# A change to a kernel

A Trainium2 kernel in raw Bass. Each change is traced through the code before it is run; then its result is given, and at the end why.

## The inputs

From the reference program:

~~~python
D_MODEL = 2048
BATCH = 1
SEQ = 512
DEPTH = 1
GLA_HEADS = 4
GLA_KEY_WIDTH = D_MODEL // 2
GLA_VAL_WIDTH = D_MODEL
GLA_DK = GLA_KEY_WIDTH // GLA_HEADS
GLA_DV = GLA_VAL_WIDTH // GLA_HEADS
GLA_GATE_RANK = 16
GLA_GATE_NORMALIZER = 16.0
GLA_CHUNK = 64
CONV_CHANNELS = D_MODEL
CONV_KERNEL = 31
PEER_HEADS = 8
PEER_N_KEYS = 128
PEER_N_EXPERTS = PEER_N_KEYS * PEER_N_KEYS
PEER_DKEY = 256
PEER_HALF = PEER_DKEY // 2
PEER_TOPK = 16
PEER_TOKEN_BLOCK = 128
EPS = 1e-6
IN_SIZES = (GLA_KEY_WIDTH, GLA_KEY_WIDTH, GLA_VAL_WIDTH, GLA_VAL_WIDTH,
            GLA_GATE_RANK, GLA_GATE_RANK, 2 * CONV_CHANNELS, D_MODEL, D_MODEL)
IN_WIDTH = 2 * GLA_KEY_WIDTH + 2 * GLA_VAL_WIDTH + 2 * GLA_GATE_RANK + 2 * CONV_CHANNELS + 2 * D_MODEL
kernel_name = "hybrid_gla_conformer_peer_encoder"
_drawn_inputs = setup_inputs
def setup_inputs(seed: int = 0) -> dict:
    key = jax.random.key(seed)
    ks = jax.random.split(key, 24)
    L, D = DEPTH, D_MODEL
    def nrm(k, shape, scale):
        return jax.random.normal(k, shape, jnp.float32) * scale
    return {
        "x": nrm(ks[0], (BATCH, SEQ, D), 1.0),
        "norm1_g": 1.0 + nrm(ks[1], (L, D), 0.02),
        "w_in": nrm(ks[2], (L, D, IN_WIDTH), D ** -0.5),
        "gla_gk_fwd_w": nrm(ks[3], (L, GLA_GATE_RANK, GLA_KEY_WIDTH), GLA_GATE_RANK ** -0.5),
        "gla_gk_fwd_b": nrm(ks[4], (L, GLA_KEY_WIDTH), 0.1),
        "gla_gk_bwd_w": nrm(ks[5], (L, GLA_GATE_RANK, GLA_KEY_WIDTH), GLA_GATE_RANK ** -0.5),
        "gla_gk_bwd_b": nrm(ks[6], (L, GLA_KEY_WIDTH), 0.1),
        "gla_onorm_g": 1.0 + nrm(ks[7], (L, GLA_HEADS, GLA_DV), 0.02),
        "gla_w_o": nrm(ks[8], (L, GLA_VAL_WIDTH, D), GLA_VAL_WIDTH ** -0.5),
        "conv_w": nrm(ks[9], (L, CONV_KERNEL, CONV_CHANNELS), CONV_KERNEL ** -0.5),
        "conv_b": nrm(ks[10], (L, CONV_CHANNELS), 0.01),
        "conv_ln_g": 1.0 + nrm(ks[11], (L, CONV_CHANNELS), 0.02),
        "conv_ln_b": nrm(ks[12], (L, CONV_CHANNELS), 0.01),
        "conv_w_pw2": nrm(ks[13], (L, CONV_CHANNELS, D), CONV_CHANNELS ** -0.5),
        "w_out": nrm(ks[14], (L, D, D), D ** -0.5),
        "norm2_g": 1.0 + nrm(ks[15], (L, D), 0.02),
        "peer_w_q": nrm(ks[16], (L, D, PEER_HEADS * PEER_DKEY), D ** -0.5),
        "peer_keys": nrm(ks[17], (L, PEER_HEADS, 2, PEER_N_KEYS, PEER_HALF), PEER_HALF ** -0.5),
        "peer_u": nrm(ks[18], (L, PEER_N_EXPERTS, D), D ** -0.5),
        "peer_v": nrm(ks[19], (L, PEER_N_EXPERTS, D), PEER_HEADS ** -0.5),
        "final_norm_g": 1.0 + nrm(ks[20], (D,), 0.02),
    }
def setup_inputs(seed=0):
    import zlib
    import numpy as np
    out = dict(_drawn_inputs(seed))
    spreads = {}
    factors = {'gla_gk_fwd_b': 3.084,
     'gla_gk_bwd_b': 3.06,
     'gla_onorm_g': 46.358,
     'conv_b': 4.042,
     'conv_ln_g': 40.974,
     'conv_ln_b': 80.518,
     'final_norm_g': 23.715,
     'norm2_g': 15.858}
    for name, (base, spread) in spreads.items():
        noise = np.random.default_rng([zlib.crc32(name.encode()), seed]).standard_normal(out[name].shape)
        drawn = base * np.exp(spread * noise) if base else spread * noise
        out[name] = __import__('jax').numpy.asarray(drawn.astype(out[name].dtype))
    for name, factor in factors.items():
        out[name] = (out[name] * factor).astype(out[name].dtype)
    return out
~~~

## The kernel

This version passes the check below. Parts that the changes do not touch are left out, as marked.

~~~python
import concourse.bass as bass
from concourse import mybir
from contextlib import ExitStack
import numpy as np
P = 128
F32 = mybir.dt.float32
U32 = mybir.dt.uint32
I32 = mybir.dt.int32
ALU = mybir.AluOpType
ACT = mybir.ActivationFunctionType
AX = mybir.AxisListType
D = 2048
T = 512
KT = D // P
NB = T // P
HEADS = 4
DK = 256
DV = 512
MT = DK // P
RANK = 16
TAPS = 31
PAD = TAPS // 2
EPS = 1e-6
PH = 8
NK = 128
TOP = 16
REF = P // 2
CLAMP = 16.0 * 80.0
LOW = -3.0e38
WQ, WK, WOG, WGLU, WGATE, WGA, WGB = 0, 8, 16, 32, 48, 64, 80
OV, OOG, OGK = 2048, 4096, 6144
R_N1, R_CB, R_LG, R_LB, R_CW = 0, 1, 2, 3, 4
R_GK = R_CW + TAPS
R_N2 = R_GK + 1
R_ON = R_N2 + 1
ROWS = R_ON + 1
T1 = T - P
T2 = T - 2 * P
NB2 = NB - 2
GL = P + PAD
KEEP = P - PAD
TN = T1 - PAD
TILE = 2048
RING = 4
QUART = KT // 4
HEAD_TILES = 8
SB_GLU0 = HEADS * HEAD_TILES
SB_OG0 = SB_GLU0 + 32
SB_MA0 = SB_OG0 + 16
SB_MB0 = SB_MA0 + 32
SB_OUT0 = SB_MB0 + 32
# ... lines 52 to 62 stand in the diff
SB_MB2 = SB_MA2 + 32
SB_OUT2 = SB_MB2 + 32
SB_WQ2 = SB_OUT2 + 16
UNITS = NB * PH
# ... lines 67 to 83 stand in the diff
FIND_AT = 6
PAIR_UNIT = 2 * PH - 3
FIRST_OF_PAIR, SECOND_OF_PAIR = (0, 3, 6), (7, 12, 13)
EARLY = {0: 3, 1: 4, 2: 5, 3: 6}
BEHIND_HEAD = {1: 2, 2: 4, 3: 5}
M2_AT, M2_EVERY = P + 4, 5
X2_AT = P + 46
RES2_AT = (P + 85, P + 89, P + 93, P + 97)
NORM2_AT = P + 98
QUERY2_AT = P + 109
SUMS_FROM = P + 106
COPY_AT = 11
CLOSE_AT, LAST_CLOSE_AT = 0, 1
PARTS_AT = (1, 2, 4, 5, 7, 8, 9, 10)
EXP_AT = 11
GATE_OUT_AT = 12
SCORES_AT = 13
SUMS_AT, ROOTS_AT, SCALE_AT = 9, 12, 14
QUERY_FROM, QUERY_STEP = 4, 4
class Chain:
    def __init__(self, eng, sem):
        self.eng, self.sem, self.n = eng, sem, 0
    def enter(self):
        self.start = self.n
    def leave(self):
        self.wait()
        self.eng.sem_inc(self.sem, self.start - self.n)
        self.n = self.start
    def mark(self, ins):
        self.n += 1
        ins.then_inc(self.sem, 1)
    def wait(self, but=0):
        self.eng.wait_ge(self.sem, self.n - but)
    def step(self, ins):
        self.mark(ins)
        self.wait()
def hold(eng, sem, value, passed):
    eng.wait_ge(sem, value)
    eng.sem_inc(passed, 1)
def hybrid_block(nc, x, x_t, col_rows, w_in, w_v, w_ga, w_gb, w_gk, gk_f_w, gk_b_w, w_o, w_oq, w_pw2, w_pwq, w_out, norm2_g, w_q,
                 keys, uv_tab, final_g, out):
    def piece(w, at):
        return w[bass.ds(at, 1)].rearrange("a p f -> p (a f)")
    ctx = ExitStack()
    with ctx:
        def sb(name, shape, dt=F32):
            return ctx.enter_context(nc.sbuf_tensor(name, shape, dt))
        def sem(name):
            return ctx.enter_context(nc.semaphore(name))
        def view(t, off, *shape):
            n = 1
            for s in shape:
                n *= s
            a = t[:, off:off + n]
            if len(shape) == 2:
                a = a.rearrange("p (a b) -> p a b", b=shape[1])
            elif len(shape) == 3:
                a = a.rearrange("p (a b c) -> p a b c", b=shape[1], c=shape[2])
# ... lines 142 to 146 left out
        RU, MG = YB, YB + 2 * SLOTS * D
        SG = MG + 4096
        arena_c = sb("arena_c", [P, SG + 1932])
        wring = sb("wring", [P, RING * TILE])
# ... lines 151 to 158 left out
        hT = view(arena_h, 0, KT, T)
# ... lines 160 to 215 left out
        sgb1 = view(arena_c, MG, KT, P)
        mgT1 = hT[:, :, 0:P]
# ... lines 218 to 220 left out
        mgT2 = hT[:, :, 0:T2]
# ... lines 222 to 225 left out
        junk_h = hT[:, :, 0:P]
# ... lines 227 to 294 left out
        ps = [ctx.enter_context(nc.psum_tensor(f"bank{n}", [P, 512], F32)) for n in range(8)]
# ... lines 296 to 339 left out
        pair = {}
        for name in ("glu0", "m0", "glu1", "ma1", "mb1", "m2"):
            pair[name] = dict(gate=sem(name + "_gate"), sig=sem(name + "_sig"), val=sem(name + "_val"),
# ... lines 343 to 346 left out
        og0 = dict(mm=sem("og0_mm"), sig=sem("og0_sig"), used=sem("og0_used"))
        og1 = dict(mm=sem("og1_mm"), sig=sem("og1_sig"), used=sem("og1_used"))
# ... lines 349 to 390 left out
        fin_ms = sem("fin_ms")
        fin_root = sem("fin_root")
        fin_y = sem("fin_y")
        fin_y_act = sem("fin_y_act")
        fin_last = sem("fin_last")
        fin_gain = sem("fin_gain")
        out_done = sem("out_done")
        block = ctx.enter_context(nc.Block())
        x_d = x[0].rearrange("(b p) d -> b p d", p=P)
        out_d = out[0].rearrange("(b p) d -> b p d", p=P)
        def block_of(a, b):
            return a[:, :, bass.ds(b * P, P)]
        def by_tile(a):
            return a.rearrange("p (k j) -> p k j", j=P)
        def slot_all(n):
            return wring[:, (n % RING) * TILE:(n % RING + 1) * TILE]
        def w_tile(n):
            return view(wring, (n % RING) * TILE, KT, P)
        def w_quart(n):
            return view(wring, (n % RING) * TILE, QUART, 512)
        def reached(m, first, count):
            at = m * NB * NB + first
            return reach[:, at:at + (count - 1) * (NB + 1) + 1:NB + 1, :]
        def reach_flat(m, first, count):
            at = m * NB * NB + first
            return reach[:, at:at + count, :].rearrange("p b t -> p (b t)")
        @block.sync
        def _(sp):
            sp.dma_start(cols[:], col_rows).then_inc(cols_in, 16)
            sp.dma_start(wgk, w_gk).then_inc(wgk_in, 16)
            for c in range(4):
                sp.dma_start(hT[:, 4 * c:4 * c + 4, :], x_t[:, 4 * c:4 * c + 4, :]).then_inc(x_in[c], 16)
            def load(n, i, per, src):
                hold(sp, w_used, i * per + (n + 1), sp_passed)
                sp.dma_start(slot_all(n), src).then_inc(w_in_slot[n % RING], 16)
            def loads(n, i, per, w, at, count):
                for m in range(count):
                    load(n + m, i, per, piece(w, at + m))
            with sp.Fori(0, HEADS) as h:
                loads(0, h, HEAD_TILES, w_in, h * 2 + WQ, 2)
                loads(2, h, HEAD_TILES, w_in, h * 2 + WK, 2)
                loads(4, h, HEAD_TILES, w_v, h * 4, 4)
            def pair_loads(first, w_gate, o_gate, w_val, o_val):
                with sp.Fori(0, KT // 2) as i:
                    loads(first, i, 4, w_gate, i * 2 + o_gate, 2)
                    loads(first + 2, i, 4, w_val, i * 2 + o_val, 2)
            def row_loads(first, w, o):
                with sp.Fori(0, KT // 4) as i:
                    loads(first, i, 4, w, i * 4 + o, 4)
            pair_loads(SB_GLU0, w_in, WGATE, w_in, WGLU)
            row_loads(SB_OG0, w_in, WOG)
            def group_loads(first, w_gate, w_val):
                with sp.Fori(0, KT // 4) as i:
                    loads(first, i, 8, w_gate, i * 4, 4)
                    loads(first + 4, i, 8, w_val, i * 4, 4)
            group_loads(SB_MA0, w_ga, w_oq)
            group_loads(SB_MB0, w_gb, w_pwq)
            row_loads(SB_OUT0, w_out, 0)
# ... lines 449 to 460 stand in the diff
                for a in range(2):
                    loads(SB_MA1 + 4 * a, j, 12, w_in, j * 4 + (WGA + 2 * a), 2)
                    loads(SB_MA1 + 4 * a + 2, j, 12, w_o, j * 4 + 2 * a, 2)
                loads(SB_MA1 + 8, j, 12, w_in, j * 2 + (WGATE + 10), 2)
                loads(SB_MA1 + 10, j, 12, w_in, j * 2 + (WGLU + 10), 2)
# ... lines 466 to 472 stand in the diff
            pair_loads(SB_MA2, w_in, WGA, w_o, 0)
            pair_loads(SB_MB2, w_in, WGB, w_pw2, 0)
            row_loads(SB_OUT2, w_out, 0)
            row_loads(SB_WQ2, w_q, 0)
            for b in range(NB - 1):
                sp.wait_ge(fin_y, b + 1)
                sp.dma_start(out_d[b], y_ready[b]).then_inc(out_done, 16)
            def last_half(half):
                return slice(half * (D // 2), (half + 1) * (D // 2))
            sp.wait_ge(fin_y, NB)
            sp.dma_start(out_d[NB - 1][:, last_half(0)], y_last[:, last_half(0)]).then_inc(out_done, 16)
            sp.wait_ge(fin_y_act, 2)
            sp.dma_start(out_d[NB - 1][:, last_half(1)], y_last[:, last_half(1)]).then_inc(out_done, 16)
            sp.wait_ge(out_done, 16 * (NB + 1))
        @block.gpsimd
        def _(pool):
            G = nc.gpsimd
            G.memset(ident[:], 0.0).then_inc(const_step, 1)
            pool.wait_ge(const_step, 1)
            G.affine_select(out=ident[:], in_=ident[:], compare_op=ALU.not_equal, fill=1.0, base=0,
                            pattern=[[-1, P]], channel_multiplier=1).then_inc(consts, 1)
            G.memset(ones_d, 1.0 / D).then_inc(consts, 1)
            G.memset(later, 1.0).then_inc(const_step, 1)
            pool.wait_ge(const_step, 2)
            G.affine_select(out=later, in_=later, compare_op=ALU.is_ge, fill=0.0, base=-1,
                            pattern=[[-1, P]], channel_multiplier=1).then_inc(consts, 1)
            G.memset(reset, 1.0).then_inc(const_step, 1)
            pool.wait_ge(const_step, 3)
            G.memset(reset.rearrange("p (c t) -> p c t", t=P)[:, :, 0:1], 0.0).then_inc(consts, 1)
            G.iota(iota_i, pattern=[[1, TOP]], base=0, channel_multiplier=0).then_inc(const_step, 1)
            pool.wait_ge(const_step, 4)
            G.tensor_copy(iota16[:], iota_i).then_inc(consts, 1)
            for U in range(2 * PH):
                pool.wait_ge(idx_ready, U + 1)
                for k in range(TOP):
                    n = U * TOP + k
                    at = bass.IndirectOffsetOnAxis(ap=idx_cur[:, U % 2, k:k + 1], axis=0)
                    pool.wait_ge(row_used, n + 1)
                    if n in BEHIND_HEAD:
                        pool.wait_ge(s_ev, 2 * (BEHIND_HEAD[n] + 1))
                    pool.indirect_dma_start(out=slot_of(n), out_offset=None, in_=uv_tab, in_offset=at)\
                        .then_inc(landed(n)[0], 16)
            def pair_gathers(idx_sem, idx, idx_first, first):
                with pool.Fori(0, PH // 2) as i:
                    for m in range(2):
                        hold(pool, idx_sem, i * 2 + (idx_first + m + 1), pool_passed)
                        for k in range(TOP):
                            n = m * TOP + k
                            at = bass.IndirectOffsetOnAxis(ap=idx[:, m, k:k + 1], axis=0)
                            hold(pool, uv_used, i * 2 * TOP + (first + n + 1), pool_passed)
                            s = n % SLOTS
                            pool.indirect_dma_start(out=uv_row[s], out_offset=None, in_=uv_tab, in_offset=at)\
                                .then_inc(uv_ready[s], 16)
            pair_gathers(idx_ready, idx_cur, 2 * PH, 0)
            pair_gathers(idx2_ready, idx_cur2, 0, PH * TOP)
        @block.scalar
        def _(act):
            A = nc.scalar.activation
            for c in range(4):
                act.wait_ge(x_in[c], 16)
                for m in range(2):
                    two_of = slice(4 * c + 2 * m, 4 * c + 2 * m + 2)
                    A(sq_x[:, two_of, :], hT[:, two_of, :], ACT.Square).then_inc(n1_sq, 1)
# ... lines 536 to 570 left out
            def two(bank, w):
                return ps[bank][:, 0:2 * w].rearrange("p (m t) -> p m t", t=w)
            def gates0(name, dst, w, base=0):
                p = pair[name]
                with act.Fori(0, KT // 4) as i:
                    for m in range(2):
                        act.wait_ge(p["gate"], i * 2 + (base + m + 1))
                        act.wait_ge(p["use"], i * 2 + (base + m + 1))
                        A(dst[:, m], two(4 + 2 * m, w), ACT.Sigmoid).then_inc(p["sig"], 1)
# ... lines 580 to 582 left out
            def og0_silu(n):
                act.wait_ge(og0["mm"], n + 1)
                A(ps[n][:, 0:2 * P], ps[n][:, 0:2 * P], ACT.Silu).then_inc(og0["sig"], 1)
            def group_gate0(n):
                p = pair["m0"]
                act.wait_ge(p["gate"], n + 1)
                act.wait_ge(p["use"], n + 1)
                A(sigm0[:, n % 2, :], ps[4 + 2 * (n % 2)][:], ACT.Sigmoid).then_inc(p["sig"], 1)
# ... lines 591 to 606 left out
            act.wait_ge(pair["m0"]["use"], 2 + 4)
# ... lines 608 to 622 left out
                    dst = h2T2[:, :, (b - 2) * P:(b - 1) * P] if b >= 2 else block_of(h2T, b)
                    A(dst[:, 4 * g:4 * g + 4, :],
                      ps[n % 8][:].rearrange("p (k t) -> p k t", t=P), ACT.Copy).then_inc(n2_ev, 1)
            def queries_out(hg, m, nb, qh):
                for c in range(2):
                    act.wait_ge(pq_mm, hg * 2 + (c + 1))
                    A(qh[:, c, 0:nb * P], ps[4 * m + c][:, 0:nb * P], ACT.Copy).then_inc(pq_ev, 1)
            def scores_out(hg, m, nb, scores, scale=1.0):
                for c in range(2):
                    act.wait_ge(s_mm, hg * 2 + (c + 1))
                    A(scores(c), ps[4 * m + 2 + c][:, 0:nb * NK].rearrange("p (b n) -> p b n", n=NK),
                      ACT.Copy, scale=scale).then_inc(s_ev, 1)
            def exponentials(first, count, w):
                act.wait_ge(sm_in, first + count)
                A(w["ee"], w["ee"], ACT.Exp).then_inc(sm_exp, count)
            act.wait_ge(out0["free"], 2 + 4)
            norm2_sum(0, junk0)
            norm2_root(0)
            def expert(U, k, dots=dotted, ahead=0):
                one = slice(k, k + 1)
                act.wait_ge(dots, U * TOP + (k + 1 + ahead))
                A(act_g[:, one], act_u[:, one], ACT.Gelu).then_inc(act_done, 1)
                act.wait_ge(act_done, U * TOP + (k + 1))
                A(act_w[:, one], act_g[:, one], ACT.Copy, scale=gate_all[:, bass.ds(U, 1), k]).then_inc(w_ready, 1)
            for h in range(PH):
                if h == 0:
                    act.wait_ge(n2_h, 1)
                queries_out(h, h % 2, 1, qh0)
                scores_out(h, h % 2, 1, lambda c: s_0[:, c, h:h + 1, :], small[:, 44:45])
                if h == 1:
                    exponentials(0, 1, work_00)
                for n, head in EARLY.items():
                    if h == head + 1:
                        expert(0, n)
            exponentials(1, PH - 1, work_0)
            def glu1_gates(j):
                p = pair["glu1"]
                for m in range(2):
                    act.wait_ge(p["gate"], 2 * j + m + 1)
                    act.wait_ge(p["use"], 2 * j + m + 1)
                    A(sig1[:, m, 0:TN], ps[m][:, 0:TN], ACT.Sigmoid).then_inc(p["sig"], 1)
            def first_taps(j):
                act.wait_ge(pair["glu1"]["use"], 2 * j + 4)
                for m in range(2):
                    t = 2 * j + m
                    A(cv[:, t, P:T], upad1[:, m, 0:T1], ACT.Identity, bias=cols[:, t, R_CB:R_CB + 1],
                      scale=cols[:, t, R_CW:R_CW + 1]).then_inc(tap1, 1)
            def og1_silu(j, s):
                for m in range(2):
                    act.wait_ge(og1["mm"], 4 * j + 2 * s + m + 1)
                    bank = ps[4 + 2 * s + m][:, 0:T1]
                    A(bank, bank, ACT.Silu).then_inc(og1["sig"], 1)
            def ma1_gates(q):
                p = pair["ma1"]
                act.wait_ge(p["gate"], q + 1)
                act.wait_ge(p["use"], q + 2)
                A(sigm1, two(6 - 2 * (q % 2), P), ACT.Sigmoid).then_inc(p["sig"], 1)
# ... lines 680 to 686 stand in the diff
                act.wait_ge(p["use"], n + 2)
                A(sigm2, two(4 + 2 * (n % 2), T2), ACT.Sigmoid).then_inc(p["sig"], 1)
            def beside(s):
                for j in range(8):
                    r = s - TURN_AT[j]
                    if r == -1:
                        glu1_gates(j)
                    if r == 0:
                        first_taps(j)
                    og_at = OG_AT if j else OG_AT_FIRST
# ... lines 697 to 703 stand in the diff
                    act.wait_ge(pair["ma1"]["use"], 2 + 8)
# ... lines 705 to 720 stand in the diff
                    for t in range(KT):
                        act.wait_ge(ln1["scaled"], t // 4 + 1)
                        ln_out(ln1, t, P, 2 * P)
                if 0 <= s - SILU2_AT < 8:
                    for t in range(2 * (s - SILU2_AT), 2 * (s - SILU2_AT) + 2):
                        act.wait_ge(ln1["scaled"], 4 + t // 2 + 1)
                        ln_out(ln1, t, 2 * P, T)
                if s == PW_AT + 9:
                    act.wait_ge(pair["mb1"]["use"], 2 + 8)
                    act.dma_start(gbc2, norm2_g.broadcast_to([P, D])).then_inc(gbc_in, 16)
                if s == NORM1_AT:
                    act.wait_ge(out1["free"], 2 + 4)
                    norm2_sum(1, junk_h)
                if s == NORM1_AT + 1:
                    norm2_root(1)
                if s == NORM1_AT + 3:
                    norm2_out(1)
                if 0 <= s - QUERY1_AT < 2 * PH and (s - QUERY1_AT) % 2 == 0:
                    h = (s - QUERY1_AT) // 2
                    queries_out(PH + h, h % 2, 1, qh1)
                    scores_out(PH + h, h % 2, 1, lambda c: s_1[:, c, h:h + 1, :])
                U, k = s // TOP, s % TOP
                if U == PAIR_UNIT:
                    for n, (start, exp_at, close) in enumerate((FIRST_OF_PAIR, SECOND_OF_PAIR)):
                        if k == exp_at:
                            exponentials(U + 1 + n, 1, work_1)
                elif U >= PH - 1 and U != PAIR_UNIT + 1 and k == EXP_AT:
                    exponentials(U + 1, 1, work_1 if U + 1 < 2 * PH else work_2)
                if 0 <= s + 1 - M2_AT < 16 * M2_EVERY and (s + 1 - M2_AT) % M2_EVERY == 0:
                    gates2((s + 1 - M2_AT) // M2_EVERY)
                if s == X2_AT:
                    act.wait_ge(pair["m2"]["use"], 2 + 8)
                    for b in range(2, NB):
                        act.dma_start(block_of(x2, b), by_tile(x_d[b])).then_inc(x_in[b], 16)
                if s == NORM2_AT:
                    act.wait_ge(out2["free"], 4 + 8)
                    act.dma_start(gbc2_2, norm2_g.broadcast_to([P, D])).then_inc(gbc_in, 16)
                    norm2_sum(2, junk2)
                    act.wait_ge(n2_sum, 3)
                    norm2_sum(3, junk2)
                if s == NORM2_AT + 1:
                    norm2_root(2)
                    norm2_root(3)
                if NORM2_AT + 3 <= s < NORM2_AT + 5:
                    norm2_out(s - NORM2_AT - 1)
                if s == QUERY2_AT:
                    queries_out(2 * PH, 0, NB2, qh2)
                    scores_out(2 * PH, 0, NB2, lambda c: s_2[:, c])
                if s == STEPS - TOP + SCORES_AT:
                    queries_out(2 * PH + 1, 0, NB2, qh2)
                    act.wait_ge(s_free, 2 * PH + 1)
                    scores_out(2 * PH + 1, 0, NB2, lambda c: s_2[:, c])
            for s in range(2, STEPS):
                if s >= len(EARLY):
                    expert(s // TOP, s % TOP)
                if s >= SUMS_FROM:
                    k = s % TOP
# ... lines 778 to 853 left out
        def _(dve):
# ... lines 855 to 860 left out
            for name, p in pair.items():
                dve.sem_inc(p["use"], 1 if name == "glu0" else 2)
            dve.sem_inc(og1["used"], 4)
# ... lines 864 to 884 left out
            for k in range(KT):
                if k % 4 == 0:
                    dve.wait_ge(glow_mm, k // 4 + 1)
                V.scalar_tensor_tensor(hT[:, k, :], hT[:, k, :], cols[:, k, R_N1:R_N1 + 1], rstd_x,
# ... lines 889 to 959 left out
            def by_two(bank, w):
                return ps[bank][:, 0:2 * w].rearrange("p (m t) -> p m t", t=w)
            dve.sem_inc(pair["glu0"]["use"], 1)
            chain.step(V.memset(upad0, 0.0))
            p = pair["glu0"]
            with dve.Fori(0, KT // 4) as i:
                chain.enter()
                for m in range(2):
                    dve.wait_ge(p["val"], i * 2 + (m + 1))
                    dve.wait_ge(p["sig"], i * 2 + (m + 1))
# ... lines 970 to 992 left out
            def og0_scale(n):
                dve.wait_ge(og0["sig"], n + 1)
                dst = oT[:, 2 * n:2 * n + 2, 0:P]
                V.tensor_tensor(dst, by_two(n, P), dst, ALU.mult).then_inc(og0["used"], 1)
# ... lines 997 to 1001 left out
            def merge0(n):
                p = pair["m0"]
                dve.wait_ge(p["val"], n + 1)
                dve.wait_ge(p["sig"], n + 1)
# ... lines 1006 to 1146 left out
            def glu1_take(j):
                p = pair["glu1"]
# ... lines 1149 to 1152 left out
                for m in range(2):
                    dve.wait_ge(p["val"], 2 * j + m + 1)
                    dve.wait_ge(p["sig"], 2 * j + m + 1)
# ... lines 1156 to 1173 left out
            def og1_scale(j, s):
                for m in range(2):
                    t = 4 * j + 2 * s + m
                    dve.wait_ge(og1["sig"], t + 1)
                    V.tensor_tensor(oT[:, t, P:T], ps[4 + 2 * s + m][:, 0:T1], oT[:, t, P:T], ALU.mult)\
                        .then_inc(og1["used"], 1)
            def ma1_merge(q):
                p = pair["ma1"]
                dve.wait_ge(p["val"], q + 1)
                dve.wait_ge(p["sig"], q + 1)
                V.tensor_tensor(mgT1[:, 2 * q:2 * q + 2, :], by_two(7 - 2 * (q % 2), P), sigm1, ALU.mult)\
                    .then_inc(p["use"], 1)
            def mb1_merge(n):
                p = pair["mb1"]
                dst = mgT1[:, 2 * n:2 * n + 2, :]
                dve.wait_ge(p["val"], n + 1)
                if n == 0:
                    dve.wait_ge(p["sig"], 8)
                else:
                    dve.wait_ge(mg1_done, n)
                V.tensor_tensor(tmp1, by_two(2 + n % 2, P), sgb1[:, 2 * n:2 * n + 2, :], ALU.mult)\
# ... lines 1195 to 1197 left out
            def merge2(n):
                p = pair["m2"]
                dst = mgT2[:, 2 * (n % 8):2 * (n % 8) + 2, :]
                dve.wait_ge(p["val"], n + 1)
                dve.wait_ge(p["sig"], n + 1)
# ... lines 1203 to 1208 left out
            def beside(s):
                for j in range(8):
                    r, steps = s - TURN_AT[j], TURN_AT[j + 1] - TURN_AT[j]
                    og_at = OG_AT if j else OG_AT_FIRST
                    if j < 4 and r in og_at:
                        og1_scale(j, og_at.index(r))
# ... lines 1215 to 1218 left out
                if 0 <= s - XC_AT < 2:
# ... lines 1220 to 1222 left out
                    for g in range(4 * (s - XC_AT), 4 * (s - XC_AT) + 4):
                        dst = cv[:, 2 * g:2 * g + 2, P:T]
                        V.tensor_tensor(dst, dst, mean, ALU.subtract).then_inc(ln1["xc"], 1)
                if s == RSTD_AT:
# ... lines 1227 to 1235 left out
                if 0 <= s - SCALE2_AT < 4:
                    for g in range(2 * (s - SCALE2_AT), 2 * (s - SCALE2_AT) + 2):
# ... lines 1238 to 1240 left out
                if 0 <= s - PW_AT < 8:
                    mb1_merge(s - PW_AT)
# ... lines 1243 to 1289 left out
            for U in range(2 * PH):
# ... lines 1291 to 1297 left out
                for k in range(TOP):
# ... lines 1299 to 1302 left out
                    takes = s in TURN_AT[:8]
                    if takes:
                        glu1_take(TURN_AT.index(s))
# ... lines 1306 to 1313 left out
            def add_sums(b, bank, free):
                for q in range(4):
                    dst = x2[:, 4 * q:4 * q + 4, b * P:b * P + P]
                    ins = V.tensor_tensor(dst, by_tile(ps[bank + q][:]), dst, ALU.add)
# ... lines 1318 to 1424 left out
        def _(pe):
# ... lines 1426 to 1433 left out
            def tile_ready(n, i=None, per=0):
                if i is None:
                    pe.wait_ge(w_in_slot[n % RING], 16 * (n // RING + 1))
                else:
                    pe.wait_ge(w_in_slot[n % RING], i * (16 // RING * per) + 16 * (n // RING + 1))
# ... lines 1439 to 1443 left out
            def gate_ranks(c):
                pe.wait_ge(x_in[c], 16)
                for k in range(4 * c, 4 * c + 4):
                    last = M(ps[6][0:32 + RANK, :], wgk[:, k, :], hT[:, k, :], start=k == 0, stop=k == KT - 1)
# ... lines 1448 to 1456 left out
            def project(slot, act_in, bank, lo=0, hi=T, at=0, normed=None):
                for k in range(KT):
                    if normed:
                        pe.wait_ge(normed, k + 1)
                    last = M(ps[bank][:, at:at + hi - lo], w_tile(slot)[:, k, :], act_in[:, k, lo:hi],
# ... lines 1462 to 1465 left out
            def scores(h, j):
                def part(bank, lo, hi, d, moving):
                    for m in range(MT):
                        last = M(ps[bank][:, lo:hi], km[:, d, m, j * P:j * P + P], moving(m),
# ... lines 1470 to 1479 left out
            for h in range(HEADS):
                for n in range(2 * MT):
                    tile_ready(n, h, HEAD_TILES)
# ... lines 1483 to 1486 left out
                    project(n, hT, 4 + n, normed=n1_done if h + n == 0 else None).then_inc(q_mm, 1)
# ... lines 1488 to 1497 left out
                for s in range(4):
                    tile_ready(4 + s, h, HEAD_TILES)
                    for k in range(QUART):
                        kk = s * QUART + k
                        for b in range(NB):
                            last = M(ps[4 + b][:], hT[:, kk, b * P:b * P + P], w_quart(s)[:, k, :],
# ... lines 1504 to 1520 left out
            def two_tiles(first, i, per, act_in, bank, lo, hi):
                for m in range(2):
                    tile_ready(first + m, i, per)
                    last = project(first + m, act_in, bank, lo, hi, m * (hi - lo))
                return last
            def pairs(name, first, val_in, lo, hi, base=0):
                p = pair[name]
                with pe.Fori(0, KT // 4) as i:
                    for m in range(2):
                        pe.wait_ge(p["use"], i * 2 + (base + m + 1))
                        two_tiles(first + 4 * m, i, 8, hT, 4 + 2 * m, lo, hi).then_inc(p["gate"], 1)
                        two_tiles(first + 4 * m + 2, i, 8, val_in, 5 + 2 * m, lo, hi).then_inc(p["val"], 1)
            pairs("glu0", SB_GLU0, hT, 0, GL)
            for n in range(8):
                if n == 4:
                    pe.wait_ge(pair["glu0"]["use"], 2 + 8)
                two_tiles(SB_OG0 + 2 * n, None, 0, hT, n, 0, P).then_inc(og0["mm"], 1)
            pe.wait_ge(og0["used"], 1)
            pe.wait_ge(ln0["added"], 1)
            M(ps[0][:, 0:P], ones_d, sq0[:, 0, :], start=True, stop=True).then_inc(ln0["sum"], 1)
            def columns(first, i, per, tokens, bank):
                for s in range(4):
                    tile_ready(first + s, i, per)
                    for k in range(QUART):
                        kk = s * QUART + k
                        last = M(ps[bank][:], tokens[:, kk, 0:P], w_quart(s)[:, k, :],
# ... lines 1547 to 1550 left out
            def groups0(first, val_in, base):
                p = pair["m0"]
                for n in range(4):
                    m = n % 2
                    pe.wait_ge(p["use"], base + n + 1)
                    columns(first + 8 * n, None, 0, hT, 4 + 2 * m).then_inc(p["gate"], 1)
# ... lines 1557 to 1560 left out
            pe.wait_ge(og0["used"], 8)
# ... lines 1562 to 1571 left out
            def project_out(i, first, lhs, nb, bank0, out, ready=None):
                for g in range(2):
                    for s in range(4):
                        tile_ready(first + 4 * g + s, i, 8)
# ... lines 1576 to 1602 left out
            def query(hg, first, i, per, m, act_in, lo, nb, qh):
                for c in range(2):
                    tile_ready(first + c, i, per)
                    project(first + c, act_in, 4 * m + c, lo, lo + nb * P).then_inc(pq_mm, 1)
                head_scores(hg, m, nb, qh)
            def out0_group(g):
                for s in range(4):
                    tile_ready(SB_OUT0 + 4 * g + s)
                    if g == 0:
                        pe.wait_ge(mg0_ev, s + 1)
                    for k in range(QUART):
                        kk = s * QUART + k
                        if kk == 0:
                            pe.wait_ge(out0["free"], g + 1)
                        last = M(ps[g % 2][:], mgT0[:, kk, :], w_quart(4 * g + s)[:, k, :],
                                 start=kk == 0, stop=kk == KT - 1)
                        if k == 0:
                            last.then_inc(w_used, 1)
                last.then_inc(out0["mm"], 1)
            def sums_turn(g):
                pe.wait_ge(out0["free"], 2 + g + 1)
                for q in range(4):
                    last = nc.tensor.transpose(ps[4 + g][:, q * P:q * P + P], x2[:, 4 * g + q, 0:P], ident[:])
                last.then_inc(n2_tr, 1)
            def first_query(c, lo, hi):
                for k in range(lo, hi):
                    if k == 0:
                        tile_ready(SB_WQ0 + c)
                    last = M(ps[c][:, 0:P], w_tile(c)[:, k, :], h2T[:, k, 0:P], start=k == 0, stop=k == KT - 1)
                    if k == (KT - 4 if c else 0):
                        last.then_inc(w_used, 1)
                return last
            for g in range(4):
                out0_group(g)
                if g:
                    sums_turn(g - 1)
            pe.wait_ge(n2_ev, 3)
            first_query(0, 0, KT - 4)
            sums_turn(3)
            pe.wait_ge(out0["free"], 2 + 4)
            first_query(1, 0, KT - 4)
            pe.wait_ge(n2_ev, 4)
            for c in range(2):
                first_query(c, KT - 4, KT).then_inc(pq_mm, 1)
            pe.wait_ge(keys_in, 16)
            head_scores(0, 0, 1, qh0)
            query(1, SB_WQ0 + 2, None, 0, 1, h2T, 0, 1, qh0)
            with pe.Fori(0, PH // 2 - 1) as i:
                for m in range(2):
                    query(i * 2 + (2 + m), SB_WQ0 + 4 + 2 * m, i, 4, m, h2T, 0, 1, qh0)
            pe.wait_ge(s_ev, 2 * PH)
            def glu1(first, i, per, before, j, turns=1):
                p = pair["glu1"]
                for m in range(2):
                    pe.wait_ge(p["use"], j * (2 * turns) + (2 * before + m + 1))
                    tile_ready(first + m, i, per)
                    project(first + m, hT, m, P + PAD, T).then_inc(p["gate"], 1)
                for m in range(2):
                    tile_ready(first + 2 + m, i, per)
                    project(first + 2 + m, hT, 2 + m, P + PAD, T).then_inc(p["val"], 1)
            def ma1(first, i, per, a, count):
                p = pair["ma1"]
                pe.wait_ge(p["use"], count)
# ... lines 1666 to 1686 stand in the diff
                    ma1(SB_MA1 + 4 * a, j, 12, a, j * 2 + (a + 1))
# ... lines 1688 to 1697 stand in the diff
                last = M(ps[0][:, 0:T1], ones_d, cv[:, t, P:T], start=t == 0, stop=t == KT - 1)
            last.then_inc(ln1["sum"], 1)
            for n in range(4):
                for t in range(4 * n, 4 * n + 4):
# ... lines 1702 to 1708 stand in the diff
                    pe.wait_ge(pair["mb1"]["use"], i * 2 + (m + 1))
                    two_tiles(SB_PW1 + 2 * m, i, 4, cv, 2 + m, P, 2 * P).then_inc(pair["mb1"]["val"], 1)
            pe.wait_ge(mg1_done, 8)
            pe.wait_ge(pair["mb1"]["sig"], 8)
            with pe.Fori(0, 2) as i:
                project_out(i, SB_OUT1, lambda kk, b: mgT1[:, kk, :], 1, 4, out1)
            norm2_turn(1)
            pe.wait_ge(n2_ev, 8)
            with pe.Fori(0, PH // 2) as i:
                for m in range(2):
                    query(i * 2 + (PH + m), SB_WQ1 + 2 * m, i, 4, m, h2T, P, 1, qh1)
            pe.wait_ge(s_ev, 4 * PH)
            pairs("m2", SB_MA2, oT, 2 * P, T)
            pe.wait_ge(pair["m2"]["use"], 2 + 8)
            pe.wait_ge(ln1["act"], 2 * KT)
            pairs("m2", SB_MB2, cv, 2 * P, T, 8)
            pe.wait_ge(pair["m2"]["use"], 2 + 16)
            with pe.Fori(0, 2) as i:
                project_out(i, SB_OUT2, lambda kk, b: mgT2[:, kk, b * P:b * P + P], NB2, 0, out2)
            for b in range(2, NB):
                norm2_turn(b)
            pe.wait_ge(n2_ev, 16)
            for c in range(2):
                tile_ready(SB_WQ2 + c, 0, 4)
                project(SB_WQ2 + c, h2T2, c, 0, T2).then_inc(pq_mm, 1)
            pe.wait_ge(row_used, SUMS_FROM + SLOTS)
            for s in range(SUMS_FROM, STEPS):
                pe.wait_ge(diag1_ready, s - SUMS_FROM + 1)
                for q in range(4):
                    last = M(ps[4 + q][:], diag1[:, s % SLOTS, :], slot_of(s)[:, D + q * 512:D + q * 512 + 512],
                             start=s == SUMS_FROM, stop=s == STEPS - 1)
                last.then_inc(uv_used if s >= STEPS - SLOTS else row_used, 1)
                if s == QUERY2_AT:
                    head_scores(2 * PH, 0, NB2, qh2)
                first = (s - QUERY2_AT - 1) * QUERY_STEP
                if 0 <= first < 2 * KT:
                    for step in range(first, first + QUERY_STEP):
                        c, kk = step // KT, step % KT
                        if kk == 0:
                            tile_ready(SB_WQ2 + 2 + c, 0, 4)
                        last = M(ps[c][:, 0:T2], w_tile(2 + c)[:, kk, :], h2T2[:, kk, :],
                                 start=kk == 0, stop=kk == KT - 1)
                        if kk == 0:
                            last.then_inc(w_used, 1)
                        if kk == KT - 1:
                            last.then_inc(pq_mm, 1)
                if s == STEPS - TOP + SCORES_AT:
                    head_scores(2 * PH + 1, 0, NB2, qh2)
            def residual(b, bank):
                for q in range(4):
                    M(ps[bank + q][:], ident[:], x2[:, 4 * q:4 * q + 4, b * P:b * P + P], start=True, stop=False)
            def products(i, heads):
                for m in range(2):
                    for k in range(TOP):
                        n = m * TOP + k
                        pe.wait_ge(diag1_ready, i * 2 * TOP + (STEPS - SUMS_FROM + n + 1))
                        for q in range(4):
# ... lines 1766 to 1771 left out
                        if 0 <= first < 2 * KT:
                            for step in range(first, first + QUERY_STEP):
                                c, kk = step // KT, step % KT
                                if kk == 0:
                                    tile_ready(SB_WQ2 + 4 + 2 * m + c, i, 4)
# ... lines 1777 to 1805 left out
_INS = ["x", "x_t", "col_rows", "w_in", "w_v", "w_ga", "w_gb", "w_gk", "gla_gk_fwd_w", "gla_gk_bwd_w",
# ... lines 1807 to 1813 left out
def laid_out(inputs):
    w_in = inputs["w_in"][0]
    out = dict(inputs)
    out["w_in"] = in_tiles(np.concatenate([w_in[:, :OV], w_in[:, OOG:OGK], w_in[:, OGK + 2 * RANK:]], axis=1))
    out["w_v"] = in_quarters(w_in[:, OV:OOG])
    ga = OGK + 2 * RANK + 2 * D
    out["w_ga"] = in_quarters(w_in[:, ga:ga + D])
    out["w_gb"] = in_quarters(w_in[:, ga + D:])
# ... lines 1822 to 1824 left out
    gk = w_in[:, OGK:OGK + 2 * RANK].reshape(KT, P, 2, RANK).transpose(1, 0, 2, 3)
# ... lines 1826 to 1853 left out
~~~

## The check

Each version is built for the chip and then run in the instruction-level simulator with its race detector on. The run must end, and the outputs must be finite and agree with the reference within bounds. A version can fail by a data race, a semaphore race, a deadlock, NaN or inf, wrong values, a read of memory that it has not written, or a refusal by the build. The simulator fills memory that was never written with NaN and refuses most reads of bytes that still belong to an earlier tile.

## Change 1, to the kernel above

~~~diff
--- before.py
+++ after.py
@@ -52,11 +52,10 @@
 SB_WQ0 = SB_OUT0 + 16
 SB_GLU1 = SB_WQ0 + 2 * PH
 SB_GB0 = SB_GLU1 + 4
-SB_OG1 = SB_GB0 + 4
+SB_OG1 = SB_GB0 + 8
 SB_MA1 = SB_OG1 + 40
 SB_MA1_LAST = SB_MA1 + 36
-SB_GB1 = SB_MA1_LAST + 8
-SB_PW1 = SB_GB1 + 4
+SB_PW1 = SB_MA1_LAST + 8
 SB_OUT1 = SB_PW1 + 16
 SB_WQ1 = SB_OUT1 + 16
 SB_MA2 = SB_WQ1 + 2 * PH
@@ -67,17 +66,16 @@
 SIDE = 3 * PH
 STEPS = 2 * PH * TOP
 SLOTS = 4
-TURN_AT = (6, 20, 32, 43, 55, 64, 73, 82, 90)
+TURN_AT = (6, 23, 35, 46, 58, 67, 76, 84, 92)
 OG_AT = (4, 7)
-OG_AT_FIRST = (6, 9)
+OG_AT_FIRST = (8, 11)
 IT_AT = (2, 5)
-X1_AT = 89
-GB_FIRST_AT = (7, 8)
-GB_AT = 89
-XC_AT, SQUARE_AT = 93, 94
-RSTD_AT = 97
-PW_AT = 99
-SCALE2_AT, SILU2_AT = 100, 101
+X1_AT = 91
+GB_FIRST_AT = (7, 8, 9, 10)
+XC_AT, SQUARE_AT = 95, 96
+RSTD_AT = 98
+PW_AT = 100
+SCALE2_AT, SILU2_AT = 101, 102
 RES1_AT = (107, 108, 109, 110)
 NORM1_AT = 111
 QUERY1_AT = 116
@@ -449,12 +447,12 @@
             row_loads(SB_WQ0, w_q, 0)
             loads(SB_GLU1, 0, 4, w_in, WGATE, 2)
             loads(SB_GLU1 + 2, 0, 4, w_in, WGLU, 2)
-            loads(SB_GB0, 0, 4, w_in, WGB, 4)
+            loads(SB_GB0, 0, 8, w_in, WGB, 8)
             with sp.Fori(0, 2) as i:
                 for turn in range(2):
                     first = SB_OG1 + 10 * turn
                     loads(first, i, 20, w_in, i * 8 + (WOG + 4 * turn), 4)
-                    loads(first + 4, i, 20, w_in, i * 4 + (WGB + 4 + 2 * turn), 2)
+                    loads(first + 4, i, 20, w_in, i * 4 + (WGB + 8 + 2 * turn), 2)
                     loads(first + 6, i, 20, w_in, i * 4 + (WGATE + 2 + 2 * turn), 2)
                     loads(first + 8, i, 20, w_in, i * 4 + (WGLU + 2 + 2 * turn), 2)
             with sp.Fori(0, 3) as j:
@@ -466,7 +464,6 @@
             for a in range(2):
                 loads(SB_MA1_LAST + 4 * a, 0, 8, w_in, WGA + 12 + 2 * a, 2)
                 loads(SB_MA1_LAST + 4 * a + 2, 0, 8, w_o, 12 + 2 * a, 2)
-            loads(SB_GB1, 0, 4, w_in, WGB + 12, 4)
             row_loads(SB_PW1, w_pw2, 0)
             row_loads(SB_OUT1, w_out, 0)
             row_loads(SB_WQ1, w_q, 0)
@@ -680,7 +677,7 @@
             def mb1_gates(n):
                 p = pair["mb1"]
                 act.wait_ge(p["gate"], n + 1)
-                A(sgb1[:, 2 * n:2 * n + 2, :], two(4 if 2 <= n < 6 else 6 + n % 2, P), ACT.Sigmoid).then_inc(p["sig"], 1)
+                A(sgb1[:, 2 * n:2 * n + 2, :], two(4 + n if n < 4 else 4, P), ACT.Sigmoid).then_inc(p["sig"], 1)
             def gates2(n):
                 p = pair["m2"]
                 act.wait_ge(p["gate"], n + 1)
@@ -697,7 +694,7 @@
                     if j < 4 and r + 1 in og_at:
                         og1_silu(j, og_at.index(r + 1))
                     if j < 4 and r == og_at[1]:
-                        mb1_gates(2 + j)
+                        mb1_gates(4 + j)
                     if j >= 4 and r + 1 in IT_AT:
                         ma1_gates(2 * (j - 4) + IT_AT.index(r + 1))
                 if s == X1_AT:
@@ -705,16 +702,12 @@
                     act.dma_start(block_of(x2, 1), by_tile(x_d[1])).then_inc(x_in[1], 16)
                 if s in GB_FIRST_AT:
                     mb1_gates(GB_FIRST_AT.index(s))
-                if s == GB_AT:
-                    mb1_gates(6)
                 if 0 <= s - SQUARE_AT < 2:
                     for t in range(8 * (s - SQUARE_AT), 8 * (s - SQUARE_AT) + 8):
                         act.wait_ge(ln1["xc"], t // 2 + 1)
                         if t >= 2:
                             act.wait_ge(ln1["sq_used"], t - 1)
                         A(sqr1[:, t % 2, :], cv[:, t, P:T], ACT.Square).then_inc(ln1["sq"], 1)
-                if s == SQUARE_AT + 4:
-                    mb1_gates(7)
                 if s == RSTD_AT:
                     act.wait_ge(ln1["ms"], 1)
                     A(rstd1, rstd1, ACT.Sqrt).then_inc(ln1["root"], 1)
@@ -1666,21 +1659,20 @@
                 two_tiles(first, i, per, hT, 6 - 2 * a, P, 2 * P).then_inc(p["gate"], 1)
                 two_tiles(first + 2, i, per, oT, 7 - 2 * a, P, 2 * P).then_inc(p["val"], 1)
             glu1(SB_GLU1, 0, 4, 0, 0)
-            for n in range(2):
-                two_tiles(SB_GB0 + 2 * n, None, 0, hT, 6 + n, P, 2 * P).then_inc(pair["mb1"]["gate"], 1)
+            for n in range(4):
+                two_tiles(SB_GB0 + 2 * n, None, 0, hT, 4 + n, P, 2 * P).then_inc(pair["mb1"]["gate"], 1)
             with pe.Fori(0, 2) as i:
                 for turn in range(2):
                     first = SB_OG1 + 10 * turn
                     for n in range(4):
-                        if n == 2:
-                            pe.wait_ge(pair["mb1"]["sig"], i * 2 + (turn + 2))
+                        pe.wait_ge(pair["mb1"]["sig"], i * 2 + (turn + n + 1))
                         pe.wait_ge(og1["used"], i * 8 + (4 * turn + n + 1))
                         tile_ready(first + n, i, 20)
                         project(first + n, hT, 4 + n, P, T).then_inc(og1["mm"], 1)
                     pe.wait_ge(og1["used"], i * 8 + (4 * turn + 4 + 1))
                     two_tiles(first + 4, i, 20, hT, 4, P, 2 * P).then_inc(pair["mb1"]["gate"], 1)
                     glu1(first + 6, i, 20, 1 + turn, i, 2)
-                    pe.wait_ge(pair["mb1"]["sig"], i * 2 + (turn + 3))
+                    pe.wait_ge(pair["mb1"]["sig"], i * 2 + (turn + 5))
             pe.wait_ge(og1["used"], 4 + KT)
             with pe.Fori(0, 3) as j:
                 for a in range(2):
@@ -1688,10 +1680,7 @@
                 glu1(SB_MA1 + 8, j, 12, 5, j)
             for a in range(2):
                 ma1(SB_MA1_LAST + 4 * a, 0, 8, a, 6 + a + 1)
-            def mb1_gate(n):
-                two_tiles(SB_GB1 + 2 * (n - 6), None, 0, hT, 6 + n % 2, P, 2 * P).then_inc(pair["mb1"]["gate"], 1)
             pe.wait_ge(pair["ma1"]["use"], 2 + 8)
-            mb1_gate(6)
             pe.wait_ge(pair["glu1"]["use"], 2 + KT)
             pe.wait_ge(cv1_done, KT)
             for t in range(KT):
@@ -1702,7 +1691,6 @@
                     pe.wait_ge(ln1["sq"], t + 1)
                     M(ps[1][:, 0:T1], ones_d, sqr1[:, t % 2, :], start=t == 0, stop=t == KT - 1)\
                         .then_inc(ln1["sq_used"], 1)
-            mb1_gate(7)
             pe.wait_ge(ln1["act"], KT)
             with pe.Fori(0, KT // 4) as i:
                 for m in range(2):
~~~

### Trace

1. The hunks, in order.
 - Constants: `SB_OG1 = SB_GB0 + 8`, `SB_GB1` removed, `SB_PW1 = SB_MA1_LAST + 8`. These touch weight-ring indices.
 - Schedule: `TURN_AT`, `OG_AT_FIRST`, `X1_AT`, `GB_FIRST_AT` (four entries), `XC_AT` to `SILU2_AT`; `GB_AT` removed.
 - sync: eight WGB tiles load first, the in-loop offset becomes `WGB + 8`, and the last four-tile load goes.
 - scalar: the bank choice in `mb1_gates`, the argument `mb1_gates(4 + j)`, and two removed late calls.
 - tensor: four initial gate groups in banks 4 to 7, a `sig` wait before each of four `og1` projections, an end-of-turn wait of `turn + 5`, and `mb1_gate` removed.

2. Ring indices. `SB_OG0` is 64, then MA0 80, MB0 112, OUT0 144, WQ0 160, `SB_GLU1` 176, `SB_GB0` 180. Now `SB_OG1` is 188, `SB_MA1` 228, `SB_MA1_LAST` 264, `SB_PW1` 272. Before, they were 184, 224, 260, GB1 268, PW1 272. Everything from PW1 on is unchanged, and all bases are multiples of 4. `tile_ready` adds `i * (16 // RING * per)`: for per 20 that is 80, five loads of 16 per slot. The count is right.

3. Do loads and uses agree in order? sync loads 176–179 (glu), 180–187 (WGB 0–7), then per turn four og, two gb, two gate and two glu tiles. tensor takes `glu1(SB_GLU1…)`, `SB_GB0 + 2 * n` for n 0–3 (180–187), then `first + n`, `first + 4`, `first + 6`. The in-loop WGB tiles are `i * 4 + 8 + 2 * turn`: 8, 10, 12, 14, each with its successor. All sixteen are loaded once, ending at 15. The removed load and the removed `mb1_gate` match. Ring and weights close.

4. Banks of the gate groups. tensor writes group n<4 to bank `4 + n` and groups 4–7 to bank 4. scalar reads `two(4 + n if n < 4 else 4, P)`. They agree, and two tiles of 128 columns fill 256 of 512 columns. `sgb1[:, 2 * n:2 * n + 2, :]` covers tiles 0–15 for n 0–7. The scalar calls are n = 0–3 at s = 7–10 and `4 + j` for j 0–3, so eight increments of `sig`.

5. Are banks 4 and 5 free for the new early groups? Their last users are odd-head queries, in banks 4 and 5, with scores in 6 and 7. `pe.wait_ge(s_ev, 2 * PH)` precedes `glu1(SB_GLU1…)`; scalar issues each head's query copies before its score copies, and the scores need those copies. All eight heads are therefore out of PSUM, and this closes.

6. Can an `og1` projection overwrite an unread gate? The wait is `i * 2 + (turn + n + 1)`. For i=0, turn 0 it is sig 1, 2, 3, 4 for banks 4, 5, 6, 7: exactly group n's sigmoid. On turn 1 it asks 2–5, already met, because the previous turn ended with `i * 2 + (turn + 5)` = 5, which frees bank 4 from group 4. For i=1, turn 0 the entry waits are 3–6 after an end wait of 6; the last end waits are 7 and 8. Only scalar increments `sig`, in order, so no other increment can satisfy these waits.

7. Can the in-loop gate overwrite bank 4 while `og1_scale` reads it? `pe.wait_ge(og1["used"], i * 8 + (4 * turn + 4 + 1))` is 5, 9, 13, 17; with the initial 4 that means scale t = 0, 4, 8, 12 has completed, the bank-4 product of that turn. Afterwards `ma1` takes banks 6/7 and 4/5 behind `used` 20 and sig 8. The Trainium skill's rule of guarding PSUM by bank is met here.

8. Circular waits, first turn. scalar: `glu1_gates(0)` s=5, `first_taps` 6, gates 0–3 at 7–10, `og1_silu(0,0)` at s=13 (r+1=8), `(0,1)` at 16, gate 4 at s=17 (r=11). vector: take at 6, `og1_scale(0,0)` at 14, `(0,1)` at 17. tensor needs `used` 5 before gate 4; that comes at vector s=14, which needs only scalar s=13. The next glu needs `use` 4, from the take at 6, and `glu1_gates(1)` runs at s=22. No cycle.

9. Middle and last turns. j=1: take 23, silu 26 and 29, scales 27 and 30, gate 5 at 30, next glu gates at 34. j=3: take 46, scales 50 and 53, gate 7 at 53. Then tensor passes sig 8 and `used` 20; `ma1_gates(0)` runs at s=59. j=7: take 84, `ma1_gates` at 85 and 88. By X1_AT=91 the merges have room; the vector lines that place `ma1_merge` are left out. Turn lengths become 17, 12, 11, 12, 9, 9, 8, 8; the earlier shortest was already 8.

10. Layer-norm part. vector subtracts at s=95 and 96, giving `xc` 4 then 8. scalar squares t 0–7 at 96 (needs xc up to 4) and 8–15 at 97 (up to 8). RSTD_AT is 98, one step after the last squares where it was two. Does that deadlock? The squares at scalar s=97 depend on the vector's subtraction at 96 and the dots of step 97, both ahead of vector s=98. It costs a stall only. The root and `ln_out` stay in the same step on both engines, as the printed scalar code shows.

11. Later steps. SCALE2 runs 101–104 in vector and SILU2 102–109 in scalar: at s=102 the wait is 5, supplied at 101. `mb1_merge` runs at 100–107, so its last call shares s=107 with `RES1_AT[0]`. Would a residual before the merge block? It would need out1, which tensor holds behind `mg1_done` 8. The residual lines are left out; the printed merge stands early in `beside` and lines 1243 to 1289 follow it, so nothing printed puts the residual first. gbc2's DMA moves to s=109 and waits for `use` 10, given by the merge at 107.

12. Removed waits. `mb1_merge(0)` waits `sig` 8, now reached at scalar s=53; tensor's later wait for 8 still holds. The removed `mb1_gate(6)` and `(7)` leave banks 6 and 7 idle, and no remaining line waits for a ninth gate.

13. Earlier writes to `sgb1`. Tiles 12–13 move from s=89 to s=42, and 14–15 from s=98 to s=53. Does another tensor share MG+1536 to MG+2048 in that window? `sgb1` is one view of 2048 elements, and its lower part was already live from s=7 through the merges. The definitions of other views in `arena_c` are left out, so an overlay on the tail cannot be excluded, but no printed line shows one. Tensor's gate input `hT[:, :, P:2P]` is unaffected by `mgT1`, which is columns 0:P.

14. Weighing. No printed line yields a certain fault. The riskiest new access is the four-bank gate prologue followed by `og1` projections into the same banks; `pe.wait_ge(pair["mb1"]["sig"], i * 2 + (turn + n + 1))` closes it. The remaining doubts are an unseen overlay on the tail of `sgb1`, which would show as a race, and the order at s=107, which would show as a hang. The forecast is a pass.

Verdict before the run: it passes the check (chance of passing: 79 in 100).

### Result

The version passed the check. It also gave the right result on a Trainium2 chip.

## Why change 1 passed

A near version failed with a data race:

~~~text
RaceCondition: Single-core race (core 0)
WRITE(wring) without proper synchronization with prior op WRITE(wring) that updates w_slot0 to 832, but this WRITE only waited on w_slot0 >= 816. Both are SDMA packets (numbered per (queue, engine) ring, over the whole run, in the order their producers registered them): prior is packets on HWDGE queue of SP (qSPDynamicHW) engines 0,1,2,3,4,5,6,7,8,9,10,11,12,13,14,15 (#210 on engine 0); current is packets on HWDGE queue of SP (qSPDynamicHW) engines 0,1,2,3,4,5,6,7,8,9,10,11,12,13,14,15 (#212 on engine 0): same ring (engine 0), but no packet from #210 up to (not including) #212 carries DMB or W [cut]
[cut]
~~~

From that version to this one (the hunks that bear on the fault; 3 others are left out):

~~~diff
--- before.py
+++ after.py
@@ -53,6 +53,6 @@
 SB_GLU1 = SB_WQ0 + 2 * PH
 SB_GB0 = SB_GLU1 + 4
-SB_OG1 = SB_GB0 + 4
-SB_MA1 = SB_OG1 + 44
+SB_OG1 = SB_GB0 + 8
+SB_MA1 = SB_OG1 + 40
 SB_MA1_LAST = SB_MA1 + 36
 SB_PW1 = SB_MA1_LAST + 8
@@ -449,12 +448,12 @@
             loads(SB_GLU1, 0, 4, w_in, WGATE, 2)
             loads(SB_GLU1 + 2, 0, 4, w_in, WGLU, 2)
-            loads(SB_GB0, 0, 4, w_in, WGB, 4)
+            loads(SB_GB0, 0, 8, w_in, WGB, 8)
             with sp.Fori(0, 2) as i:
                 for turn in range(2):
-                    first, gates = SB_OG1 + 10 * turn, 2 + 2 * turn
-                    loads(first, i, 22, w_in, i * 8 + (WOG + 4 * turn), 4)
-                    loads(first + 4, i, 22, w_in, i * 6 + (WGB + 4 + 2 * turn), gates)
-                    loads(first + 4 + gates, i, 22, w_in, i * 4 + (WGATE + 2 + 2 * turn), 2)
-                    loads(first + 6 + gates, i, 22, w_in, i * 4 + (WGLU + 2 + 2 * turn), 2)
+                    first = SB_OG1 + 10 * turn
+                    loads(first, i, 20, w_in, i * 8 + (WOG + 4 * turn), 4)
+                    loads(first + 4, i, 20, w_in, i * 4 + (WGB + 8 + 2 * turn), 2)
+                    loads(first + 6, i, 20, w_in, i * 4 + (WGATE + 2 + 2 * turn), 2)
+                    loads(first + 8, i, 20, w_in, i * 4 + (WGLU + 2 + 2 * turn), 2)
             with sp.Fori(0, 3) as j:
                 for a in range(2):
@@ -1662,20 +1660,18 @@
                 two_tiles(first + 2, i, per, oT, 7 - 2 * a, P, 2 * P).then_inc(p["val"], 1)
             glu1(SB_GLU1, 0, 4, 0, 0)
-            for n in range(2):
-                two_tiles(SB_GB0 + 2 * n, None, 0, hT, 6 + n, P, 2 * P).then_inc(pair["mb1"]["gate"], 1)
+            for n in range(4):
+                two_tiles(SB_GB0 + 2 * n, None, 0, hT, 4 + n, P, 2 * P).then_inc(pair["mb1"]["gate"], 1)
             with pe.Fori(0, 2) as i:
                 for turn in range(2):
                     first = SB_OG1 + 10 * turn
                     for n in range(4):
-                        if n == 2:
-                            pe.wait_ge(pair["mb1"]["sig"], i * 3 + (turn + 2))
+                        pe.wait_ge(pair["mb1"]["sig"], i * 2 + (turn + n + 1))
                         pe.wait_ge(og1["used"], i * 8 + (4 * turn + n + 1))
-                        tile_ready(first + n, i, 22)
+                        tile_ready(first + n, i, 20)
                         project(first + n, hT, 4 + n, P, T).then_inc(og1["mm"], 1)
-                    for n in range(1 + turn):
-                        pe.wait_ge(og1["used"], i * 8 + (4 * turn + 4 + n + 1))
-                        two_tiles(first + 4 + 2 * n, i, 22, hT, 4 + n, P, 2 * P).then_inc(pair["mb1"]["gate"], 1)
-                    glu1(first + 6 + 2 * turn, i, 22, 1 + turn, i, 2)
-                    pe.wait_ge(pair["mb1"]["sig"], i * 3 + (2 * turn + 3))
+                    pe.wait_ge(og1["used"], i * 8 + (4 * turn + 4 + 1))
+                    two_tiles(first + 4, i, 20, hT, 4, P, 2 * P).then_inc(pair["mb1"]["gate"], 1)
+                    glu1(first + 6, i, 20, 1 + turn, i, 2)
+                    pe.wait_ge(pair["mb1"]["sig"], i * 2 + (turn + 5))
             pe.wait_ge(og1["used"], 4 + KT)
             with pe.Fori(0, 3) as j:
~~~

The easiest place to break was the weight ring. `slot_all(n)` fixes a tile's slot at build time as `n % RING`, so a loop body must load a multiple of four tiles, or the next trip restarts out of step. This version keeps it so: eight WGB tiles load before the loop, and each trip loads 2 × 10 = 20 tiles, five per slot. `loads(first + 4, i, 20, …, 2)` and `tile_ready(first + n, i, 20)` match that: 80 added per trip.

The near version loaded 22 per trip from `SB_OG1` = 184. The last two tiles were 204 (slot 0) and 205 (slot 1); then the second trip reloaded 184 into slot 0. Tile 204's load brings `w_slot0` to 16 × (204 // 4 + 1) = 832. The new load comes two loads later, as #210 and #212 in the message. `hold` counts uses in load order. `w_used` starts with `RING - 1` credits (those lines are left out), so the new load waits for the first matmul of the tile three loads back, 203, which lies in slot 3. In slot 0 that covers only tile 200, that is 816, exactly the value waited for. The message names the slot and the packets, not the tiles. Six SP DMAs come before the ring loads, so #210 and #212 fit loads 204 and 206, counted from 0: the two sides of the trip boundary.

The rule comes from the code and the message; the Trainium skill agrees that one queue does not order two DMAs. The `sig` waits before each `og1` projection keep the four gate banks safe.

The trace in hindsight. The forecast was right. Step 2 decided it: bases stay multiples of 4, and "80, five loads of 16 per slot" is the property that the near version lost with 22. Steps 3 and 6 closed load order and gate banks; their counts recompute. Step 5 rested on the left-out body of `head_scores`, step 9 on the unprinted place of `ma1_merge`, step 11 on the residual lines and step 13 on the other views in `arena_c`. The pass settles the doubt about the order at s=107 as a hang, and the overlay on the tail of `sgb1` as a race in the simulator; the chip run gave the right result.

To carry over. When tiles move into or out of a loop that uses a ring with build-time slot numbers, check that the loads per trip are still a multiple of the ring's length, and that the load and wait sides each use the count of tiles in their own trip.
